# A change to a kernel

A Trainium2 kernel in raw Bass. Each change is traced through the code before it is run; then its result is given, and at the end why.

## The inputs

From the reference program:

~~~python
D_MODEL = 1024
BATCH = 1
SEQ = 1024
DEPTH = 1
DEC_BATCH = 1
DEC_SEQ = 32
PAST_LEN = 128
CHUNK = 64
Q_BLOCK = 128
RMS_EPS = 1e-6
NEG_INF = -1e30
MLA_HEADS = 8
QK_NOPE = 64
QK_ROPE = 32
QK_DIM = QK_NOPE + QK_ROPE
V_DIM = 64
Q_LORA = 256
KV_LORA = 128
ROPE_BASE = 10000.0
ATTN_SCALE = QK_DIM ** -0.5
RWKV_HEADS = 8
RWKV_HEAD = 64
RWKV_DIM = RWKV_HEADS * RWKV_HEAD
W_LORA = 64
A_LORA = 64
G_LORA = 128
LN_X_EPS = 64e-5
N_BRANCH = 2
BRANCH_DIM = 512
MLA_COLS = Q_LORA + KV_LORA + QK_ROPE
RWKV_COLS = 3 * RWKV_DIM + W_LORA + A_LORA + G_LORA
GATE_COLS = N_BRANCH * D_MODEL
IN_COLS = MLA_COLS + RWKV_COLS + GATE_COLS
N_GROUPS = 4
EXPERTS_PER_GROUP = 8
N_EXPERTS = N_GROUPS * EXPERTS_PER_GROUP
EXPERT_FF = 256
TOP_K = 2
MOE_BLOCK = 128
kernel_name = "hybrid_mla_rwkv7_hiermoe_stream_step"
~~~

The reference program's inputs, by name, type and shape:

~~~text
x_prompt: float32 [1, 1024, 1024]
x_sample: float32 [1, 32, 1024]
cache_kv_latent: float32 [1, 1, 128, 128]
cache_k_rope: float32 [1, 1, 128, 32]
state_wkv: float32 [1, 1, 8, 64, 64]
state_shift: float32 [1, 1, 1, 1792]
norm_mix_g: float32 [1, 1024]
w_in: float32 [1, 1024, 4256]
q_norm_g: float32 [1, 256]
w_uq: float32 [1, 256, 8, 96]
kv_norm_g: float32 [1, 128]
w_ukv: float32 [1, 128, 8, 128]
q_head_norm_g: float32 [1, 96]
k_head_norm_g: float32 [1, 96]
rwkv_mu: float32 [1, 1792]
rwkv_w0: float32 [1, 512]
rwkv_w2: float32 [1, 64, 512]
rwkv_a0: float32 [1, 512]
rwkv_a2: float32 [1, 64, 512]
rwkv_g2: float32 [1, 128, 512]
rwkv_k_k: float32 [1, 512]
rwkv_k_a: float32 [1, 512]
rwkv_r_k: float32 [1, 8, 64]
rwkv_lnx_g: float32 [1, 512]
rwkv_lnx_b: float32 [1, 512]
w_out: float32 [1, 2, 512, 1024]
norm_ffn_g: float32 [1, 1024]
w_router_group: float32 [1, 1024, 4]
b_router_group: float32 [1, 4]
w_router_expert: float32 [1, 1024, 4, 8]
b_router_expert: float32 [1, 4, 8]
w_expert_gate: float32 [1, 32, 1024, 256]
w_expert_up: float32 [1, 32, 1024, 256]
w_expert_down: float32 [1, 32, 256, 1024]
~~~

## The kernel

This version passes the check below. Parts that the changes do not touch are left out, as marked.

~~~python
import math
from contextlib import ExitStack
import concourse.bass as bass
from concourse import mybir
F32 = mybir.dt.float32
I32 = mybir.dt.int32
U32 = mybir.dt.uint32
ALU = mybir.AluOpType
ACT = mybir.ActivationFunctionType
AX = mybir.AxisListType.X
P = 128
D = 1024
DC = D // P
SEQ, DEC, PAST = 1024, 32, 128
NPT = SEQ // P
NT = NPT + 1
PAST_TILE = NT
# ... lines 18 to 79 left out
def inputs_stage(nc, io, early, held, block):
    HK = H * QK // 2
    with ExitStack() as c:
# ... lines 83 to 250 left out
        def _(dve):
# ... lines 252 to 270 left out
            def shifted(t):
# ... lines 272 to 278 left out
                elif t == NT - 2:
# ... lines 280 to 360 left out
        def _(act):
# ... lines 362 to 364 left out
            def root(t):
                act.wait_ge(r_ms, t + 1)
                act.activation(rs[:, t:t + 1], rs[:, t:t + 1], ACT.Sqrt).then_inc(r_root, 1)
# ... lines 368 to 415 left out
            root(0)
# ... lines 417 to 422 left out
            root(1)
            for t in range(NT):
# ... lines 425 to 428 left out
                if t + 2 < NT:
                    square(t + 2)
                    root(t + 2)
# ... lines 432 to 516 left out
def mixing(nc, io, early, held, inputs, hand_over, block):
    LEVELS = (2, 4, 8, 16, 32, 64)
    NL = len(LEVELS)
    TURNED = sum(2 * w <= 32 for w in LEVELS)
    UNITS, UW = 4, 512
    ITEMS = UNITS * NT
    LAST = NT - 1
    levels_of = lambda t: NL if t < LAST else sum(w < DEC for w in LEVELS)
    there = lambda t: 0 <= t < NT
    with ExitStack() as c:
# ... lines 527 to 543 left out
        BLOCKS_IN_TURN = [(h, g) for j in range(H // 2) for h in (j, j + H // 2) for g in range(2)]
        wa2, g2, ident, vecs, ln, same_head, causal, first, merge_mask, state_given = (early["consts"][n] for n in (
            "wa2 g2 ident vecs ln same_head causal first merge_mask state_given").split())
        w0, a0, k_k, k_a, r_k = (vecs[:, ZT + PAIRS * n:ZT + PAIRS * (n + 1)] for n in range(5))
        wg = [early["wg"][0], sb("wg1", [P, DC, UW])]
        hT = [early["hT"][0], sb("hT1", [P, DC, P])]
        hT_tail = sb("hT_tail", [P, DC, DEC])
        logits = [sb(f"logits{j}", [P, UW]) for j in range(2)]
        zms = early["zm"]
        la = sb("la", [P, P])
        sg = sb("sg", [P, P])
        kk = sb("kk", [P, PAIRS, P])
        kn = sb("kn", [P, PAIRS, P])
        sig = sb("sig", [P, PAIRS, P])
        av = sb("av", [P, PAIRS, P])
        cs = sb("cs", [P, PAIRS, P])
        csm = sig
        one = sb("one", [P, P])
        bias = sb("bias", [P, 2])
        eW = [sb(f"eW{m}", [P, PAIRS, P]) for m in range(3)]
        wc = [sb(f"wc{j}", [P, PAIRS]) for j in range(3)]
        k2 = sb("k2", [P, PAIRS, P])
        art = [sb(f"art{j}", [P, PAIRS, 2 * P]) for j in range(2)]
        bt = sb("bt", [P, PAIRS, P])
        kt = sb("kt", [P, PAIRS, P])
        rkk = kn
        tok = [sb(f"tok{j}", [P, 3, RD]) for j in range(2)]
        bon = [sb(f"bon{j}", [P, H]) for j in range(2)]
        gs = [sb(f"gs{j}", [P, RD]) for j in range(3)]
        M = [sb(f"M{j}", [P, H, 2, 2 * P]) for j in range(2)]
        T = sb("T", [P, H, HALF_T])
        U = [sb(f"U{j}", [P, H, HALF_T]) for j in range(2)]
        U_left = sb("U_left", [P, H, HALF_T])
        U_right = sb("U_right", [P, H, HALF_T])
        ident64 = sb("ident64", [P, HALF_T])
        L = [sb(f"L{i}", [P, H, Q if i < 2 else HALF_T]) for i in range(4)]
        low_of = lambda i: L[i % 2] if i < TURNED else L[i - 2]
        X = sb("X", [P, RD])
        W = sb("W", [P, RD])
        S = [sb(f"S{j}", [P, PAIRS, P]) for j in range(2)]
        grown = sb("grown", [P, PAIRS, P])
        y = sb("y", [P, H, RH])
        normed = sb("normed", [P, RD])
        bonus = sb("bonus", [P, RD])
        st = sb("st", [P, 2, H])
        (set_done, lora_in, kk_sq, lora_done, gate_done, gate_copied, kk_ready, w_sig, a_sig, nn_ready, nn_root,
         cs_ready, e_ready, inverse_ready, feats_ready, v_turned, v_copied, rows_done, rows_copied, bon_done, bon_copied, wc_ready,
         gram_done, gram_copied, T_ready, U_ready, low_done, low_copied, merge_done, merged, x_done, x_copied, w_done, w_copied,
         y_done, y_copied, d_done, s_ready, var_ready, var_root, out_ready, ob_stored, state_out, state_stored,
         logits_done, logits_copied, bonus_ready, lower_copied, U_begun, no_logits, tail_in, y_scaled, pool_step, dve_step) = (sem(n) for n in (
             "set_done lora_in kk_sq lora_done gate_done gate_copied kk_ready w_sig a_sig nn_ready nn_root "
             "cs_ready e_ready inverse_ready feats_ready v_turned v_copied rows_done rows_copied bon_done bon_copied wc_ready "
             "gram_done gram_copied T_ready U_ready low_done low_copied merge_done merged x_done x_copied w_done w_copied "
             "y_done y_copied d_done s_ready var_ready var_root out_ready ob_stored state_out state_stored "
             "logits_done logits_copied bonus_ready lower_copied U_begun no_logits tail_in y_scaled pool_step dve_step").split())
        logits_stored = [sem("logits_stored0"), sem("logits_stored1")]
        zm_in, hT_in, wg_in = ([early[f"{n}0"], sem(f"{n}1")] for n in ("zm_in", "hT_in", "wg_in"))
        consts_in = early["consts_in"]
        next_ones = hand_over()
        CONSTS = 11
        def after(eng, sem, n):
            if n > 0:
# ... lines 606 to 612 stand in the diff
        item_of = lambda f: f + f // LAST
        QUADS = [slice(DEC * n, DEC * n + DEC) for n in range(P // DEC)]
        FOLDED = UW // len(QUADS)
# ... lines 616 to 622 stand in the diff
        @block.sync
        def _(sp):
            def load_hT(f):
                if f >= UNITS * LAST:
                    return
                if f >= 2:
                    sp.wait_ge(logits_done, item_of(f - 2) + 1)
                sp.dma_start(hT[f % 2][:], io["hT_d"][f % LAST]).then_inc(hT_in[f % 2], 16)
            def load_wg(u):
                after(sp, logits_done, (u - 1) * NT)
                col = u % 2 * D + u // 2 * UW
                sp.dma_start(wg[u % 2][:], io["w_gates"][:, :, col:col + UW]).then_inc(wg_in[u % 2], 16)
            def load_zm(n):
                after(sp, bon_done, n - 1)
                after(sp, v_turned, n - 1)
                sp.dma_start(zms[n % 2][:], io["zm_d"][n]).then_inc(zm_in[n % 2], 16)
            def store_logits(q):
                sp.wait_ge(logits_copied, q + 1)
                if tile_of(q) < LAST:
                    sp.dma_start(io["gate_d"][tile_of(q), :, unit_of(q), :], logits[q % 2][:]).then_inc(logits_stored[q % 2], 16)
                    return
                for n, rows in enumerate(QUADS):
                    sp.dma_start(io["gate_d"][LAST, 0:DEC, unit_of(q), n * FOLDED:(n + 1) * FOLDED],
                                 logits[q % 2][rows, 0:FOLDED]).then_inc(logits_stored[q % 2], 16)
            sp.wait_ge(*inputs["z_done"])
            load_hT(1)
            sp.wait_ge(*inputs["zm_stored"])
            load_zm(1)
            inputs["store_z"](sp)
            inputs["store_heads"](sp)
            load_hT(2)
            store_logits(0)
            inputs["store_row"](sp)
            inputs["stored"](sp)
            load_hT(3)
            store_logits(1)
            load_wg(1)
# ... lines 660 to 674 stand in the diff
                            load_wg(unit_of(q) + 2)
                        store_logits(q)
                        q += 1
                if s + 3 < NT:
                    load_zm(s + 3)
                if s == 1:
                    for n in range(2):
                        sp.dma_start(io["gate_d"][LAST, DEC:, 2 * n:2 * n + 2, :], io["x"][LAST, DEC:, :].rearrange("p (a b) -> p a b", a=2)).then_inc(no_logits, 16)
                if s == LAST:
                    sp.wait_ge(state_out, 1)
                    sp.dma_start(io["wkv"][0], grown[:]).then_inc(state_stored, 16)
            sp.wait_ge(out_ready, NT)
            sp.dma_start(io["ob_d"][LAST], y[:]).then_inc(ob_stored, 16)
            sp.wait_ge(state_out, 2)
            sp.dma_start(io["wkv"][1], grown[:]).then_inc(state_stored, 16)
            sp.wait_ge(state_stored, 32)
            sp.wait_ge(ob_stored, 16 * NT)
            for j in range(2):
                sp.wait_ge(logits_stored[j], stores_upto(ITEMS + j))
            sp.wait_ge(no_logits, 32)
        @block.gpsimd
        def _(pool):
            pool.wait_ge(*inputs["z_done"])
            pool.memset(bias[:, 0:1], CENTRE)
            pool.memset(bias[:, 1:2], -CENTRE)
            pool.memset(one[:], 1.0).then_inc(set_done, 1)
            pool.wait_ge(inputs["over"], 1)
            pool.memset(L[2][:], 0.0)
            pool.memset(U_left[:], 0.0)
            pool.memset(S[0][:], 0.0).then_inc(set_done, 1)
            pool.wait_ge(lora_done, 1)
            pool.wait_ge(v_copied, 1)
            pool.wait_ge(gram_copied, PAIRS)
            give_back(pool, inputs["sems"])
            prime(pool, next_ones)
            step = InOrder(pool, pool_step)
            pool.wait_ge(consts_in, 16 * CONSTS)
            by_head = lambda a: a.rearrange("p (h d) -> p h d", h=H)
            yf = y[:].rearrange("p h d -> p (h d)")
            for t in range(NT):
                pool.wait_ge(v_copied, t + 1)
                pool.wait_ge(bon_copied, t + 1)
                step(pool.tensor_tensor(by_head(bonus[:]), by_head(tok[t % 2][:, 2, :]), spread(bon[t % 2][:].unsqueeze(2), [P, H, RH]), ALU.mult))
                pool.tensor_tensor(bonus[:], bonus[:], ln[:, 1, :], ALU.add).then_inc(bonus_ready, 1)
                pool.wait_ge(bonus_ready, t + 1)
                if t == LAST:
                    break
                pool.wait_ge(y_scaled, t + 1)
                step(pool.tensor_tensor(yf, yf, ln[:, 0, :], ALU.mult))
                step(pool.tensor_tensor(yf, yf, bonus[:], ALU.add))
                pool.wait_ge(gate_copied, t + 1)
                pool.tensor_tensor(yf, yf, gs[t % 3][:], ALU.mult).then_inc(out_ready, 1)
                pool.wait_ge(out_ready, t + 1)
        @block.vector
        def _(dve):
            step = InOrder(dve, dve_step)
            dve.wait_ge(consts_in, 16 * CONSTS)
            dve.wait_ge(*inputs["mixed"])
            step(dve.tensor_tensor(ident64[:], ident[:, 0:HALF_T], ident[:, HALF_T:], ALU.add))
            col = lambda a, n: spread(a.unsqueeze(2), [P, n, P])
            r_of, k_of = lambda n: zms[n % 2][:, 0:PAIRS], lambda n: zms[n % 2][:, PAIRS:2 * PAIRS]
            heads = lambda a: spread(a.unsqueeze(2), [P, H, RH])
# ... lines 737 to 753 left out
            def keys(n):
                dve.wait_ge(nn_root, n + 1)
                step(dve.reciprocal(kn[:], kn[:]))
                step(dve.tensor_tensor(kk[:], kk[:], kn[:], ALU.mult))
# ... lines 758 to 792 left out
            def start_T(n):
# ... lines 794 to 796 left out
                after(dve, low_done, NL * n)
# ... lines 798 to 800 left out
            def next_state(t):
                dve.wait_ge(d_done, t + 1)
                if t == LAST:
# ... lines 804 to 810 left out
                if t < LAST - 1:
                    ins.then_inc(s_ready, 1)
                    return
                step(ins)
                dve.tensor_scalar(grown[:], S_next[:], float(math.exp(CENTRE)), None, ALU.mult).then_inc(state_out, 1)
                if t == LAST - 1:
                    dve.wait_ge(state_out, 1)
                    dve.tensor_scalar(S_next[:], state_given[:], float(math.exp(-CENTRE)), None, ALU.mult).then_inc(s_ready, 1)
            def centred(t):
                dve.wait_ge(y_copied, t + 1)
                yt = y
                step(dve.tensor_reduce(st[:, 0], yt[:], AX, ALU.add))
                step(dve.tensor_scalar(st[:, 0], st[:, 0], 1.0 / RH, None, ALU.mult))
                step(dve.tensor_tensor(yt[:], yt[:], heads(st[:, 0]), ALU.subtract))
            def variance(t):
                yt, xh = y, normed[:].rearrange("p (h d) -> p h d", h=H)
                step(dve.tensor_tensor(xh, yt[:], yt[:], ALU.mult))
                step(dve.tensor_reduce(st[:, 1], xh, AX, ALU.add))
                dve.tensor_scalar(st[:, 1], st[:, 1], 1.0 / RH, GN_EPS, ALU.mult, ALU.add).then_inc(var_ready, 1)
            def finish(t):
                yt = y
                yf = yt[:].rearrange("p h d -> p (h d)")
                dve.wait_ge(var_root, t + 1)
                step(dve.reciprocal(st[:, 1], st[:, 1]))
                ins = dve.tensor_tensor(yt[:], yt[:], heads(st[:, 1]), ALU.mult)
                if t < LAST:
                    ins.then_inc(y_scaled, 1)
                    return
                step(ins)
                step(dve.tensor_tensor(yf, yf, ln[:, 0, :], ALU.mult))
                dve.wait_ge(bonus_ready, t + 1)
                step(dve.tensor_tensor(yf, yf, bonus[:], ALU.add))
                dve.wait_ge(gate_copied, t + 1)
                dve.tensor_tensor(yf, yf, gs[t % 3][:], ALU.mult).then_inc(out_ready, 1)
            def low(t, i):
                if i == NL - 1:
                    return
                dve.wait_ge(low_done, NL * t + i + 1)
                lo = low_of(i)
                mask = spread(merge_mask[:, i, :].unsqueeze(1).unsqueeze(1), [P, 2, H // 2, Q])
                dve.tensor_tensor(lo[:, :, 0:Q].rearrange("p (b h) i -> p b h i", b=2),
                                  solve[:, :, 0:P].rearrange("p b (h i) -> p b h i", i=Q), mask, ALU.mult).then_inc(low_copied, 1)
            def merge(t, i):
                w = LEVELS[i]
                u = U[t % 2]
                if i == NL - 1:
                    return
                dve.wait_ge(merge_done, NL * t + i + 1)
                halves = lambda a: a[:].rearrange("p (b h) (j e i) -> p b (h j) e i", b=2, e=2, i=w)
                flat = lambda n: solve[:, :, n * P:n * P + P].rearrange("p b (j i) -> p b j i", i=w)
                ins = dve.tensor_tensor(halves(T)[:, :, :, 0, :], halves(T)[:, :, :, 0, :], flat(1), ALU.add)
                if i >= TURNED:
                    for q, half in enumerate(HALVES):
                        right = u[half].rearrange("p h (j e i) -> p (h j) e i", e=2, i=w)[:, :, 1, :]
                        ins = dve.tensor_tensor(right, right, solve[half, q, 2 * P:].rearrange("p (j i) -> p j i", i=w), ALU.add)
                ins.then_inc(merged, 1)
                if i < TURNED:
                    dve.wait_ge(merged, NL * t + i + 1)
                    for of_T, of_U in blocks(t):
                        ins = dve.transpose(of_U, of_T)
                    ins.then_inc(U_ready, 1)
            for s in range(-1, NT + 1):
                step.lap()
                t, n = s - 1, s + 1
# ... lines 875 to 881 stand in the diff
                        if k == 0:
# ... lines 883 to 900 stand in the diff
                if there(n):
                    start_T(n)
            finish(LAST)
        @block.scalar
        def _(act):
            def lora(n):
                act.wait_ge(zm_in[n % 2], 16 * (n // 2 + 1))
                after(act, lora_done, n)
                after(act, gate_done, n)
                act.activation(la[0:W_LORA, :], zms[n % 2][0:W_LORA, 12, :], ACT.Tanh)
                act.activation(sg[:], zms[n % 2][:, 13, :], ACT.Sigmoid).then_inc(lora_in, 1)
            def squares(n):
                act.wait_ge(kk_ready, n + 1)
                after(act, feats_ready, n)
                act.activation(kn[:], kk[:], ACT.Square).then_inc(kk_sq, 1)
            def sigmoids(n):
                act.wait_ge(lora_done, n + 1)
                after(act, cs_ready, n)
                after(act, e_ready, 3 * n)
                after(act, inverse_ready, n)
                for to, bank, off, done in ((sig, C0, w0, w_sig), (av, C1, a0, a_sig)):
                    for p in range(PAIRS):
                        ins = act.activation(to[:, p, :], banks[bank][:, p * P:(p + 1) * P], ACT.Sigmoid, bias=off[:, p:p + 1])
                    ins.then_inc(done, 1)
            def key_root(n):
                act.wait_ge(nn_ready, n + 1)
                act.activation(kn[:], kn[:], ACT.Sqrt).then_inc(nn_root, 1)
            def decay(n):
                act.wait_ge(cs_ready, n + 1)
                if n == 0:
                    act.wait_ge(set_done, 1)
                after(act, feats_ready, n)
                after(act, s_ready, n - 2)
                for m, (src, b, sign) in enumerate(((cs, 1, 1.0), (csm, 0, -1.0), (cs, 0, -1.0))):
                    act.activation(eW[m][:], src[:], ACT.Exp, bias=bias[:, b:b + 1], scale=sign * KAPPA).then_inc(e_ready, 1)
                rows = P if n < LAST else DEC
                act.activation(wc[n % 3][:], cs[:, :, rows - 1], ACT.Exp, scale=-KAPPA).then_inc(wc_ready, 1)
            def gate(n):
                act.wait_ge(gate_done, n + 1)
                after(act, out_ready, n - 2)
                act.activation(gs[n % 3][:], banks[C0][:], ACT.Copy).then_inc(gate_copied, 1)
            def values(n):
                act.wait_ge(v_turned, n + 1)
                after(act, y_done, n - 1)
                after(act, bonus_ready, n - 1)
                act.activation(tok[n % 2][:, 2, :], banks[XD][:], ACT.Copy).then_inc(v_copied, 1)
            def rows(n):
                act.wait_ge(rows_done, n + 1)
                after(act, d_done, n - 1)
                act.activation(tok[n % 2][:, 0, :], banks[C0][:], ACT.Copy)
                act.activation(tok[n % 2][:, 1, :], banks[C1][:], ACT.Copy).then_inc(rows_copied, 1)
            def bonus_factors(n):
                act.wait_ge(bon_done, n + 1)
                after(act, bonus_ready, n - 1)
                act.activation(bon[n % 2][:], banks[XD][:, 0:H], ACT.Copy).then_inc(bon_copied, 1)
            def copy_x(t):
                act.wait_ge(x_done, t + 1)
                act.activation(X[:], banks[XD][:], ACT.Copy).then_inc(x_copied, 1)
            def copy_w(t):
                act.wait_ge(w_done, t + 1)
                act.activation(W[:], banks[WY][:], ACT.Copy).then_inc(w_copied, 1)
            def copy_lower(t):
                if t < LAST:
                    act.wait_ge(merged, NL * t + NL - 1)
# ... lines 965 to 967 left out
                for h in (0, H // 2):
                    for g, to in ((0, U_left), (1, U_right))[0:2 if t < LAST else 1]:
                        a, b = column_of(h), place_of(h, g)
                        ins = act.activation(to[HALVES[g], a:a + H // 2, :], U[t % 2][HALVES[side_of(h, g)], b:b + H // 2, :], ACT.Copy)
                ins.then_inc(lower_copied, 1)
            def last_low(t):
                act.wait_ge(low_done, NL * t + NL)
                act.activation(low_of(NL - 1)[:, 0:H // 2, :], solve[:, 0, 0:2 * P].rearrange("p (h i) -> p h i", h=H // 2), ACT.Copy).then_inc(low_copied, 1)
            def last_merge(t):
                act.wait_ge(merge_done, NL * t + NL)
                after(act, w_done, t)
                act.activation(U_right[0:HALF_T, :, :].rearrange("p (b h) i -> p b h i", b=2),
                               solve[0:HALF_T, :, 2 * P:].rearrange("p b (h i) -> p b h i", h=H // 2), ACT.Copy).then_inc(merged, 1)
            def copy_y(t):
                act.wait_ge(y_done, t + 1)
                after(act, ob_stored, 16 * t)
                act.activation(y[:], banks[WY][:].rearrange("p (h d) -> p h d", h=H), ACT.Copy).then_inc(y_copied, 1)
            def root(t):
                act.wait_ge(var_ready, t + 1)
                act.activation(st[:, 1], st[:, 1], ACT.Sqrt).then_inc(var_root, 1)
            done = [0]
            def copy_logits():
                q = done[0]
                act.wait_ge(logits_done, q + 1)
                after(act, logits_stored[q % 2], stores_upto(q))
                n = UW if tile_of(q) < LAST else FOLDED
                act.activation(logits[q % 2][:, 0:n], banks[FILLS[q % 2]][:, 0:n], ACT.Copy).then_inc(logits_copied, 1)
                done[0] += 1
            def copy_logits_upto(matmuls):
                while done[0] < ITEMS and parts_upto(done[0] + 1) <= matmuls:
                    copy_logits()
            issued = BEGUN
            for s in range(-1, NT + 1):
                t, n = s - 1, s + 1
                for k in range(2 * NL):
                    issued = min(parts_upto(ITEMS), issued + fill_of(s, k))
                    if k == 0:
                        if there(n):
                            lora(n)
                        if there(t):
                            copy_x(t)
                        if there(n):
                            squares(n)
                    copy_logits_upto(issued)
                    if there(n):
                        if k == 2:
                            sigmoids(n)
                            key_root(n)
                        if k == 3:
                            decay(n)
                            gate(n)
                        if k == 6:
                            values(n)
                        if k == 7:
                            rows(n)
                        if k == 8:
                            bonus_factors(n)
                    if there(t):
                        if k == 2:
                            copy_w(t)
                        if k == 5:
                            copy_y(t)
                    if there(s) and k == 10:
                        copy_lower(s)
                    if there(s) and levels_of(s) == NL:
                        if k == 10:
# ... lines 1034 to 1040 stand in the diff
            filled = [0, 0]
            def fill(count):
                for _ in range(count):
                    q, part = filled
                    if q == ITEMS:
                        return
                    u = unit_of(q)
                    if part == 0:
                        if tile_of(q) < LAST:
                            pe.wait_ge(hT_in[full_of(q) % 2], 16 * (full_of(q) // 2 + 1))
                        else:
                            pe.wait_ge(tail_in, 16)
                        if tile_of(q) == 0:
                            pe.wait_ge(wg_in[u % 2], 16 * (u // 2 + 1))
                        after(pe, logits_copied, q - 1)
                    for k in range(DC * part // parts_of(q), DC * (part + 1) // parts_of(q)):
                        if tile_of(q) < LAST:
                            mm = pe.matmul(banks[FILLS[q % 2]][:], hT[full_of(q) % 2][:, k, :], wg[u % 2][:, k, :], start=(k == 0), stop=(k == DC - 1))
                            continue
                        for n, rows in enumerate(QUADS):
                            mm = pe.matmul(banks[FILLS[q % 2]][rows, 0:FOLDED], hT_tail[:, k, :], wg[u % 2][:, k, n * FOLDED:(n + 1) * FOLDED],
                                           start=(k == 0), stop=(k == DC - 1), tile_position=(0, DEC * n))
                    filled[:] = (q, part + 1) if part + 1 < parts_of(q) else (q + 1, 0)
                    if filled[1] == 0:
                        mm.then_inc(logits_done, 1)
            def lora(n):
                if n == 0:
                    pe.wait_ge(*inputs["turned_copied"])
                pe.wait_ge(lora_in, n + 1)
                after(pe, gram_copied, PAIRS * n)
                for p in range(PAIRS):
                    cols = slice(p * P, (p + 1) * P)
                    pe.matmul(banks[C0][:, cols], wa2[0:W_LORA, cols], la[0:W_LORA, :], start=True, stop=True)
                    pe.matmul(banks[C1][:, cols], wa2[W_LORA:, cols], zms[n % 2][W_LORA:, 12, :], start=True, stop=True)
                pe.wait_ge(kk_sq, n + 1)
                after(pe, bon_copied, n)
                after(pe, x_copied, n - 1)
                for p in range(PAIRS):
                    mm = pe.matmul(banks[XD][:, p * P:(p + 1) * P], same_head[:], kn[:, p, :], start=True, stop=True)
                mm.then_inc(lora_done, 1)
            def gate(n):
                pe.wait_ge(w_sig, n + 1)
                pe.matmul(banks[C0][:], sg[:], g2[:], start=True, stop=True).then_inc(gate_done, 1)
            def values(n):
                after(pe, s_ready, n - 1)
                pe.wait_ge(nn_ready, n + 1)
                for p in range(PAIRS):
                    mm = pe.transpose(banks[XD][:, p * P:(p + 1) * P], zms[n % 2][:, 2 * PAIRS + p, :], ident[:])
                mm.then_inc(v_turned, 1)
            def rows(n):
                pe.wait_ge(inverse_ready, n + 1)
                pe.wait_ge(gate_copied, n + 1)
                pe.wait_ge(a_sig, n + 1)
                for p in range(PAIRS):
                    cols = slice(p * P, (p + 1) * P)
                    pe.transpose(banks[C0][:, cols], kt[:, p, :], ident[:])
                    mm = pe.transpose(banks[C1][:, cols], bt[:, p, :], ident[:])
                mm.then_inc(rows_done, 1)
            def bonus_factors(n):
                pe.wait_ge(feats_ready, n + 1)
                pe.wait_ge(v_copied, n + 1)
                for p in range(PAIRS):
# ... lines 1103 to 1129 left out
            def solved(t):
                pe.wait_ge(x_copied, t + 1)
                pe.wait_ge(merged, NL * t + levels_of(t))
# ... lines 1133 to 1135 left out
                for h in range(H):
                    cols = slice(h * RH, (h + 1) * RH)
                    if t == LAST:
# ... lines 1139 to 1143 left out
            def state(t):
                real = P if t < LAST else DEC
# ... lines 1146 to 1155 left out
                mm.then_inc(d_done, 1)
            def outputs(t):
                for p in range(PAIRS):
                    for q in HALVES:
                        pe.matmul(banks[WY][q, p * P:(p + 1) * P], art[t % 2][:, p, P:][:, q], S[t % 2][:, p, :], start=True, stop=False)
                    for h in (2 * p, 2 * p + 1):
                        cols = slice(h * RH, (h + 1) * RH)
                        for q in HALVES:
                            pe.matmul(banks[WY][q, cols], M[t % 2][:, h, 0, P:][:, q], W[:, cols], start=False, stop=False)
                        for q in HALVES:
                            mm = pe.matmul(banks[WY][q, cols], M[t % 2][:, h, 1, P:][:, q], tok[t % 2][:, 2, cols],
                                           start=False, stop=(h % 2 == 1))
                mm.then_inc(y_done, 1)
            def low(t, i):
                if i == 0:
                    pe.wait_ge(T_ready, t + 1)
                    after(pe, merged, NL * t)
                else:
                    pe.wait_ge(merged, NL * t + i)
                m = M[t % 2]
                if i == NL - 1:
                    for h in IN_TURN:
                        out = solve[HALVES[side_of(h, 1)], 0, h % (H // 2) * RH:(h % (H // 2) + 1) * RH]
                        mm = pe.matmul(out, m[0:HALF_T, h, 0, HALF_T:P], T[0:HALF_T, slot_of(h, 0), :], start=True, stop=True)
                else:
                    for h, g in BLOCKS_IN_TURN:
                        left = T[HALVES[g], slot_of(h, g), :].rearrange("p (j e i) -> p j e i", e=2, i=LEVELS[i])[:, :, 0, :]
                        out = solve[HALVES[side_of(h, g)], g, h % (H // 2) * Q:(h % (H // 2) + 1) * Q]
                        mm = pe.matmul(out, m[HALVES[g], h, 0, HALVES[g]], left, start=True, stop=True)
                mm.then_inc(low_done, 1)
            def merge(t, i):
                u, lo = U[t % 2], low_of(i)
                pe.wait_ge(low_copied, NL * t + i + 1)
                if 1 <= i <= TURNED:
                    pe.wait_ge(U_ready, TURNED * t + i)
                if i == NL - 1:
                    for h in IN_TURN:
                        row, col = side_of(h, 1), 2 * P + h % (H // 2) * RH
                        mm = pe.matmul(solve[0:HALF_T, row, col:col + RH], lo[HALVES[row], h % (H // 2), :],
                                       u[HALVES[row], place_of(h, 1), :], start=True, stop=True)
                else:
                    for h, g in BLOCKS_IN_TURN:
                        row, at = side_of(h, g), place_of(h, g)
                        col = P + h % (H // 2) * Q
                        mm = pe.matmul(solve[HALVES[g], row, col:col + Q], u[HALVES[row], at, :], lo[HALVES[row], at, 0:Q], start=True, stop=True)
                    if i >= TURNED:
                        for h, g in BLOCKS_IN_TURN:
                            row, at = side_of(h, g), place_of(h, g)
                            col = 2 * P + at * Q
                            mm = pe.matmul(solve[HALVES[row], row, col:col + Q], lo[HALVES[row], at, :], u[HALVES[row], at, Q:], start=True, stop=True)
                mm.then_inc(merge_done, 1)
            pe.wait_ge(*inputs["kv_copied"])
            fill(BEGUN)
            inputs["turn_heads"](pe)
            pe.wait_ge(consts_in, 16 * CONSTS)
            for s in range(-1, NT + 1):
                t, n = s - 1, s + 1
                if s == 0:
                    pe.wait_ge(set_done, 2)
                for k in range(2 * NL):
                    solving = there(s) and k // 2 < levels_of(s)
# ... lines 1217 to 1227 stand in the diff
                        if k == 4:
                            state(t)
                        if k == 5:
                            outputs(t)
                    if there(n):
                        if k == 1:
                            lora(n)
                        if k == 3:
                            gate(n)
                        if k == 6:
                            values(n)
                        if k == 7:
                            rows(n)
                        if k == 8:
                            bonus_factors(n)
                        if k >= 8:
                            products(n, k - 8)
    return sems
def load_head(sp, io, early, h, j, sem):
    head = lambda x: x[:, :, bass.ds(h, 1), :]
    sp.dma_start(early["qT"][j], head(io["qT_d"][0:NT]).rearrange("t d o n -> d t (o n)")).then_inc(sem, 16)
    sp.dma_start(early["kT"][j], head(io["kT_d"]).rearrange("t d o n -> d t (o n)")).then_inc(sem, 16)
    sp.dma_start(early["v"][j], head(io["v_d"]).rearrange("t p o n -> p t (o n)")).then_inc(sem, 16)
def attention(nc, io, keep, early, signals, used):
    STEPS = NT
    with ExitStack() as c:
        sb = lambda n, s: c.enter_context(nc.sbuf_tensor("c_" + n, s, F32))
        sem = lambda n: signals[n]
        ps = lambda n, s: c.enter_context(nc.psum_tensor("c_" + n, s, F32))
        score = [ps(f"score{i}", [P, 2, 512]) for i in range(2)]
        turned = [ps(f"turned{i}", [P, 512]) for i in range(3)]
        acc = ps("acc", [P, 512])
        ident = sb("ident", [P, P])
        qT, kT, v = early["qT"], early["kT"], early["v"]
        qT[1], kT[1], v[1] = sb("qT1", [QK, NT, P])[:], sb("kT1", [QK, NT + 1, P])[:], sb("v1", [P, NT + 1, VD])[:]
        probs = [keep["gate"][1].rearrange("p a b -> p (a b)")[:, i * NPT * P:(i + 1) * NPT * P] for i in range(2)]
        probsT = [keep["o"][1].rearrange("p a (b c) -> p (a b) c", c=P), sb("probsT1", [P, NPT, P])]
        top = sb("top", [P, 2])
        total = sb("total", [P, 3])
        inv = sb("inv", [P, 1])
        out = [sb(f"out{j}", [P, NT, VD]) for j in range(2)]
        (const_in, score_done, score_free, top_ready, exp_done, turn_done, turn_dve, turn_act, pv_done, acc_copied,
         total_free, dve_step) = (sem(n) for n in (
             "const_in score_done score_free top_ready exp_done turn_done turn_dve turn_act pv_done acc_copied "
             "total_free dve_step").split())
        head_in = [early["head_in0"], sem("head_in1")]
        HEAD_START = (0, START)
        out_stored = [sem("out_stored0"), sem("out_stored1")]
        begun = keep["begun"]
        block = c.enter_context(nc.Block())
        keys = [[(k, P) for k in range(i + 1)] for i in range(NPT)] + [[(PAST_TILE, P), (NPT, DEC)]]
        width = [sum(n for _, n in ks) for ks in keys]
        ROUND = 2 * STEPS
        ROUNDS = H // 2
        head_of = lambda p: p // STEPS % 2
        TILE_ORDER = (NPT - 1, 0, NPT - 2, 1, NPT - 3, 2, NPT - 4, NPT, 3)
        tile_of = lambda p: TILE_ORDER[p % STEPS]
        WIDE = sum(len(ks) > 4 for ks in keys)
        wide_before = lambda u, p: 2 * WIDE * u + WIDE * (p // STEPS) + sum(len(keys[TILE_ORDER[n]]) > 4 for n in range(p % STEPS))
        def banks_of(p):
            lone, pair = ((1, (0, 2)), (2, (0, 1)))[head_of(p)]
            if len(keys[tile_of(p)]) > 4:
# ... lines 1290 to 1296 left out
        def _(sp):
# ... lines 1298 to 1318 left out
            sp.dma_start(begun["o0"][:, 1, :], io["ob_d"][NPT].rearrange("p h d -> p (h d)")).then_inc(keep["begun_in"]["o"], 16)
# ... lines 1320 to 1326 left out
        def _(dve):
# ... lines 1328 to 1335 left out
            def copy_turned(u, p):
                s, bank, to = tile_of(p), turned[banks_of(p)[0]], probsT[p % 2]
                n = min(4, len(keys[s]))
# ... lines 1339 to 1370 left out
        def _(act):
# ... lines 1372 to 1384 left out
            def copy_turned(u, p):
                n = len(keys[tile_of(p)])
# ... lines 1387 to 1402 left out
        def _(pe):
# ... lines 1404 to 1417 left out
            def turn(u, p):
                b, s = p % 2, tile_of(p)
                wide = len(keys[s]) > 4
                pe.wait_ge(exp_done, ROUND * u + p + 1 + START)
                for n, (_, m) in enumerate(keys[s]):
# ... lines 1423 to 1426 left out
            def values(u, p):
# ... lines 1428 to 1430 left out
                if len(keys[s]) > 4:
                    pe.wait_ge(turn_act, wide_before(u, p) + 1 + START)
                pe.wait_ge(acc_copied, G + START)
                for n, (k, m) in enumerate(keys[s]):
                    for q in (slice(0, P // 2), slice(P // 2, P)):
                        mm = pe.matmul(acc[q, 0:VD], probsT[p % 2][0:m, n, q], v[j][0:m, k, :], start=(n == 0), stop=(n == len(keys[s]) - 1))
# ... lines 1437 to 1451 left out
def merge(nc, io, keep, next_ones, block):
    UNITS = 4
    with ExitStack() as c:
# ... lines 1455 to 1458 left out
        wr, br, ident, before, g_ffn, count_up, real, token, places, nobody, fold, g_cols = (begun[n] for n in "wr br ident before g_ffn count_up real token places nobody fold g_cols".split())
# ... lines 1460 to 1486 left out
        run, route, table, row_of = keep["run"], keep["route"], keep["table"], keep["row_of"]
# ... lines 1488 to 1512 left out
        def _(sp):
            def load_o(t):
# ... lines 1515 to 1518 left out
                sp.dma_start(o[t % 2][:, 1, :], io["ob_d"][TILES[t]].rearrange("p h d -> p (h d)")).then_inc(o_in[t % 2], 16)
# ... lines 1520 to 1781 left out
        def _(pe):
# ... lines 1783 to 1808 left out
            def project(t, u, between=None):
# ... lines 1810 to 1812 left out
                elif u == 0:
                    pe.wait_ge(mixed_done, 1)
                elif u <= 2:
# ... lines 1816 to 1910 left out
        run, route = keep["run"], keep["route"]
# ... lines 1912 to 1928 left out
        over = sb("over", [P, NT, 2])
# ... lines 1930 to 2242 left out
            run=sb("run", [P, NE]),
# ... lines 2244 to 2284 left out
def lay_out(inputs):
    import numpy as np
    i = {k: np.ascontiguousarray(v) for k, v in inputs.items()}
# ... lines 2288 to 2302 left out
        of = 2 * b * (np.arange(P // 4) // b)
# ... lines 2304 to 2346 left out
SCRATCH = dict(h2_d=(NT, P, D), oa_d=(NT, P, H, VD), ob_d=(NT, P, H, RH), hT_d=(NT, P, DC, P), gate_d=(NT, P, 4, 512), zm_d=(NT, P, ZT, P), v_d=(NT + 1, P, H, VD), qT_d=(NT + 1, QK, H, P), kT_d=(NT + 1, QK, H, P))
def kernel(**inputs):
# ... lines 2349 to 2353 left out
    io = {n: nc.dram_tensor(n, a.shape, mybir.dt.from_np(a.dtype), kind="ExternalInput").ap() for n, a in arrays.items()}
    for n, s in OUTPUTS.items():
        io[n] = nc.dram_tensor(n, s, F32, kind="ExternalOutput").ap()
    for n, s in SCRATCH.items():
        io[n] = nc.dram_tensor(n, s, F32, kind="Internal").ap()
# ... lines 2359 to 2372 left out
~~~

## The check

Each version is built for the chip and then run in the instruction-level simulator with its race detector on. The run must end, and the outputs must be finite and agree with the reference within bounds. A version can fail by a data race, a semaphore race, a deadlock, NaN or inf, wrong values, a read of memory that it has not written, or a refusal by the build. The simulator fills memory that was never written with NaN and refuses most reads of bytes that still belong to an earlier tile.

## Change 1, to the kernel above

~~~diff
--- before.py
+++ after.py
@@ -606,7 +606,7 @@
                 eng.wait_ge(sem, n)
         unit_of, tile_of = lambda q: q // NT, lambda q: q % NT
         FILL_FIRST = (3,) * NL + (2,) * NL
-        FILL_STEADY = (2, 2, 2, 2, 3, 2, 2, 4, 2, 1, 1, 2)
+        FILL_STEADY = (3, 2, 0, 3, 0, 6, 2, 4, 1, 1, 1, 2)
         FILL_TAIL = (2, 2, 2, 2, 2, 2, 2, 2, 1, 1, 1, 1)
         FILL_END = (1, 0, 0, 2, 0, 1, 4, 0, 0, 0, 0, 0)
         full_of = lambda q: q - unit_of(q)
@@ -616,7 +616,7 @@
         parts_of = lambda q: DC if tile_of(q) < LAST else 2
         parts_upto = lambda q: (q // NT * NT - q // NT + q % NT) * DC + q // NT * 2
         BEGUN = 6
-        fill_upto = lambda s: BEGUN + sum(fill_of(i, k) for i in range(-1, s + 1) for k in range(2 * NL))
+        fill_upto = lambda s, k: BEGUN + sum(fill_of(i, j) for i in range(-1, s + 1) for j in range(2 * NL if i < s else k + 1))
         stores_upto = lambda q: 16 * sum(1 if tile_of(i) < LAST else len(QUADS) for i in range(q % 2, q, 2))
         def fill_of(s, k):
             return (FILL_FIRST if s < 0 else FILL_STEADY if s < LAST else FILL_TAIL if s == LAST else FILL_END)[k]
@@ -660,15 +660,17 @@
             sp.dma_start(hT_tail[:], io["hT_d"][LAST][:, :, 0:DEC]).then_inc(tail_in, 16)
             q = 2
             for s in range(-1, NT + 1):
-                if s >= 2:
-                    sp.wait_ge(out_ready, s - 1)
-                    sp.dma_start(io["ob_d"][s - 2], y[:]).then_inc(ob_stored, 16)
-                for item in range(6):
-                    if s == LAST and item == 2:
+                items = 0
+                for k in range(2 * NL):
+                    if s >= 2 and k == 5:
+                        sp.wait_ge(out_ready, s - 1)
+                        sp.dma_start(io["ob_d"][s - 2], y[:]).then_inc(ob_stored, 16)
+                    if s == LAST and items == 2:
                         sp.wait_ge(bon_done, NT)
                         sp.wait_ge(v_turned, NT)
                         load_head(sp, io, early, 0, 0, early["head_in0"])
-                    if q < ITEMS and parts_upto(q + 1) <= fill_upto(s):
+                    while q < ITEMS and parts_upto(q + 1) <= fill_upto(s, k):
+                        items += 1
                         if tile_of(q) < LAST:
                             load_hT(full_of(q) + 2)
                         elif unit_of(q) + 2 < UNITS:
@@ -875,7 +877,7 @@
                 for k in range(2 * NL):
                     if there(s) and k // 2 < levels_of(s):
                         (low, merge)[k % 2](s, k // 2)
-                    if there(t) and k == 8:
+                    if t == LAST and k == 8:
                         centred(t)
                         variance(t)
                     if there(n):
@@ -883,18 +885,23 @@
                             keys_squared(n)
                         if k == 2:
                             sums(n)
-                        if k == 3:
+                        if k == 4:
                             decays(n)
-                        if k == 4:
-                            keys(n)
                         if k == 6:
                             scaled_inverse(n)
                         if k == 7:
                             scaled_ar(n)
                         if k >= 8:
                             products(n, k - 8)
-                    if k == 1 and there(t - 1):
-                        finish(t - 1)
+                    if there(t - 1):
+                        if k == 0:
+                            centred(t - 1)
+                        if k == 1:
+                            variance(t - 1)
+                        if k == 4:
+                            finish(t - 1)
+                    if there(n) and k == 4:
+                        keys(n)
                     if there(t):
                         if k == 5:
                             next_state(t)
@@ -1034,7 +1041,9 @@
                             last_low(s)
                         if k == 11:
                             last_merge(s)
-                    if there(t) and k == 11:
+                    if there(t - 1) and k == 2:
+                        root(t - 1)
+                    if t == LAST and k == 11:
                         root(t)
         @block.tensor
         def _(pe):
@@ -1217,11 +1226,13 @@
                     if k == 0:
                         if there(t):
                             right_side(t)
-                        fill(fill_of(s, k))
+                        fill(fill_of(s, k) - 1 if solving else fill_of(s, k))
                     if solving:
                         (low, merge)[k % 2](s, k // 2)
                     if k > 0:
                         fill(fill_of(s, k))
+                    elif solving:
+                        fill(1)
                     if there(t):
                         if k == 2:
                             solved(t)
~~~

### Trace

1. The hunks in order.
 - `FILL_STEADY` gets new entries (logits parts on the tensor queue, banks `FILLS`, `logits_done`).
 - `fill_upto` takes `(s, k)`.
 - The sync loop becomes per-k: the `ob_d` store from `y` moves to k == 5; `items` replaces the fixed `for item in range(6)`; a `while` stores logits; `load_head` (buffers `early["qT"][0]`, `kT[0]`, `v[0]`, semaphore `head_in0`) hangs on `items == 2`.
 - On Vector, `centred`, `variance` and `finish` of tile t-1 go to k = 0, 1, 4 of step s; the last tile keeps k == 8; `decays` moves to 4 and `keys` goes after `finish`.
 - On Scalar, `root(t - 1)` is at k == 2, and `root(LAST)` stays at 11.
 - On Tensor, one fill part of k = 0 moves behind `low`.

2. Fill totals. With NL = 6, a step has 12 values of k. The old steady row sums to 25; the new one is 3+2+0+3+0+6+2+4+1+1+1+2 = 25. The total is BEGUN 6 + 30 + 8·25 + 20 + 8 = 264, and `parts_upto(36)` = 32·8 + 8 = 264. The counts agree.

3. Does the split fill lose a part? For s = 0..7 it gives 2 then 1; for s = 8 it gives 1 then 1; for s = -1 and s = 9 `solving` is false, so the whole count goes at once. Scalar adds `fill_of(s, k)` for the same k. No part is lost.

4. Can the single `y` now deadlock? In a middle step s = 4, t = 3, t-1 = 2. Vector `centred(2)` waits for `y_copied` 3, given by `copy_y(2)` at step 3, k = 5. `variance(2)` at k = 1 gives `var_ready` 3; Scalar `root(2)` at k = 2 gives `var_root` 3; `finish(2)` at k = 4 gives `y_scaled` 3; Pool multiplies and raises `out_ready` to 3. Sync at k = 5 waits `out_ready, s - 1` = 3 and stores `ob_d[2]`. Scalar `copy_y(3)` at k = 5 waits `ob_stored` 48, which is three stores. The chain runs forward, and the overwrite of `y` is behind the store.

5. Does sync, blocked at k = 5, hold back logits that Scalar needs to reach `copy_y`? Scalar calls `copy_logits_upto(issued)` before `copy_y`, and `copy_logits(q)` needs the store of q-2. A full item has 8 parts and the fill at k = 5 is 6, so q and q-2 would need at least 8 parts between their ends where either of items q-1 and q is full; at most one of those two is a tail item. Thus q-2 ends at an earlier k and sync stores it before blocking. This closes.

6. Last tile. At s = 9, t = 8: `finish(7)` at k = 4 reads `st[:, 1]`, and `centred(8)` and `variance(8)` rewrite `st` at k = 8 on the same queue, through `step`. `copy_y(8)` waits `ob_stored` 128, which is stores 0..7, the last at s = 9, k = 5. `root(8)` is at k = 11, and then comes `finish(LAST)`. The order `root(7)`, `root(8)` keeps `var_root` monotone.

7. Moves of `keys` and `decays`: the body of `decays` and the tail of `sums` are in left-out lines, so their signals cannot be settled. `keys(n)` waits for `nn_root`, from `key_root(n)` at k = 2 on Scalar; PE `rows(n)` comes only at k = 7. Nothing printed shows a cycle.

8. Sync loop, item counts at s = LAST = 8. Is `load_head` still issued exactly once? The old loop tested `item == 2` against a Python counter that takes 2 once. The new test `if s == LAST and items == 2` runs at every k, while `items` changes only when an item ends. Before s = 8, `fill_upto` is 6 + 30 + 200 = 236. `parts_upto(31)` = (27-3+4)·8 + 6 = 230 and `parts_upto(32)` = 238, so q enters the step as 31.

9. With `FILL_TAIL` the running totals are 238, 240, 242, 244, 246, 248, 250, 252, 253, 254, 255, 256 for k = 0..11. Item 31 (238) ends at k = 0, so `items` = 1. Item 32 (`parts_upto(33)` = 246) ends at k = 4, so `items` = 2. Item 33 (254) ends at k = 9, so `items` = 3. The test stands before the `while`, so it is true at k = 5, 6, 7, 8 and 9. `load_head` is traced five times instead of once.

10. Is anything between the copies? The waits are `bon_done, NT` and `v_turned, NT`, both already met after the first call. From k = 5 to k = 9 no other item is due (item 33 ends only at 254), and the `ob_d` store at k = 5 comes before the first copy. Sync thus issues 15 DMAs back to back: `early["qT"][0]`, `early["kT"][0]` and `early["v"][0]` are each written five times. No wait on `head_in0` lies between. The Trainium skill's DMA page says two DMAs through one engine or queue are not ordered in their writes, and that only a completion semaphore orders them. So writes of the same SBUF bytes overlap unordered.

11. The same fault in the count: one call adds 48 to `head_in0`, five add 240. The attention waits on it are left out, but with this surplus a later wait on it could be met by the increments of these copies before the load that it needs has landed. That is a later consequence; the write-write overlap comes at the second call itself.

12. Forecast: the fill arithmetic and the `y` chain hold. The repeated `load_head` is certain on every schedule, since the loop is unrolled in Python. The five loads write the same SBUF bytes with nothing between them, so the race detector should report a data race first, ahead of the surplus in `head_in0`. The values would be identical, so wrong numbers are not the first sign.

Verdict before the run: it fails with a data race (chance of passing: 4 in 100).

### Result

The version failed with a data race.

~~~text
RaceCondition: Single-core race (core 0)
WRITE(r_zm) without proper synchronization with prior op WRITE(r_zm) that updates r_head_in0 to 16, but this WRITE only waited on r_head_in0 >= 0. Both are SDMA packets (numbered per (queue, engine) ring, over the whole run, in the order their producers registered them): prior is packets on HWDGE queue of SP (qSPDynamicHW) engines 0,1,2,3,4,5,6,7,8,9,10,11,12,13,14,15 (#211 on engine 0); current is packets on HWDGE queue of SP (qSPDynamicHW) engines 0,1,2,3,4,5,6,7,8,9,10,11,12,13,14,15 (#214 on engine 0): same ring (engine 0), but no packet from #211 up to (not including) #214 carries DMB or  [cut]
Prior Instruction I-2995 :  SP DMACopy wait:S[b_v_turned]>=9 out=[dt.float32@r_zm_set:[[3584, 96], [128, 9], [1, 128]]] in=[dt.float32@qT_d_set:[[1024, 96], [98304, 9], [1, 128]]] queue=qSPDynamicHW mode=Copy oob_is_err=True cce_op=AluOpType.bypass single_packet=False ant_dge_precooked=True  update:S[r_head_in0]+=16
Current Instruction I-3000 :  SP DMACopy wait:S[b_v_turned]>=9 out=[dt.float32@r_zm_set:[[3584, 96], [128, 9], [1, 128]]] in=[dt.float32@qT_d_set:[[1024, 96], [98304, 9], [1, 128]]] queue=qSPDynamicHW mode=Copy oob_is_err=True cce_op=AluOpType.bypass single_packet=False ant_dge_precooked=True  update:S[r_head_in0]+=16
~~~

## Trying a fix

Steps 9 and 10 found it. I-2995 and I-3000 are the `qT` loads of two `load_head` calls, ring packets #211 and #214, three loads apart; the second waited only for `head_in0` >= 0. The message is cut after "DMB or". One call must remain.

~~~diff
--- before.py
+++ after.py
@@ -661,15 +661,13 @@
             q = 2
             for s in range(-1, NT + 1):
-                items = 0
                 for k in range(2 * NL):
                     if s >= 2 and k == 5:
                         sp.wait_ge(out_ready, s - 1)
                         sp.dma_start(io["ob_d"][s - 2], y[:]).then_inc(ob_stored, 16)
-                    if s == LAST and items == 2:
+                    if s == LAST and k == 5:
                         sp.wait_ge(bon_done, NT)
                         sp.wait_ge(v_turned, NT)
                         load_head(sp, io, early, 0, 0, early["head_in0"])
                     while q < ITEMS and parts_upto(q + 1) <= fill_upto(s, k):
-                        items += 1
                         if tile_of(q) < LAST:
                             load_hT(full_of(q) + 2)
~~~

`k == 5` holds once in step `LAST`, at the place of the first of the five calls, after item 32 and before item 33. `head_in0` then gains 48, not 240, and no buffer is written twice there. The removed counter had no other use. The remaining risk is a fault hidden behind this one, likeliest in the moved Vector work, whose bodies are partly left out; the printed waits close without a cycle. Chance of passing: 87 in 100.

The patched version passed the check.

The run confirms that one `load_head` call removes the reported race and that the change's other hunks pass with it in the simulator; no hunk was tested alone, and the patched version was not run on a chip. It cures the fault: `k == 5` holds once at `LAST`, the old waits stay, and no wait is added. It gives up no part of the change, and the printed code shows no second place to mend.

## Why change 1 failed

The rule that decides is from the Trainium skill's DMA page: writes of two DMAs are not ordered by sharing a queue or an engine, and a dependent DMA needs a wait on the first one's completion semaphore. Before the change, `for item in range(6)` took the value 2 once per step, and `s == LAST` holds in one step, so the load was issued once.

A chip could still be harmed although the copies carry identical values: a wait on `head_in0` could pass on increments from a mix of copies while a load that it needs has not landed. Those waits are left out, and this was not run.

The trace in hindsight. The forecast was right: a data race, reported at the second call. Steps 8 to 10 decided it, and they hold. Step 6 is wrong on one detail: the last write of `st[:, 1]` in `variance` is not wrapped in `step` but raises `var_ready`; its conclusion does not depend on that. Step 7 rested on left-out bodies, and step 11's consequence on left-out waits. The patched version keeps the moved `keys` and `decays`, so its pass settles the doubt of step 7 for the simulator. It does not have the surplus of step 11, so that consequence stays untested.

To carry over. When a one-time action is guarded by a counter and the enclosing loop changes, list every trip on which the guard holds. A counter that stays at the tested value over several trips repeats the action, and a repeated DMA to the same bytes needs a completion wait between the copies.
